# A change to a kernel

A Trainium2 kernel in Tile for eight cores. Each change is traced through the code before it is run; then its result is given, and at the end why.

## The inputs

From the reference program:

~~~python
D_MODEL = 1024
BATCH = 1
SEQ = 256
DEPTH = 2
HEAD_DIM = 64
MLA_HEADS = 4
MLA_Q_LORA = 256
MLA_KV_LORA = 128
MLA_NOPE = 64
MLA_ROPE = 32
MLA_V = 64
DIL_HEADS = 6
DIL_PATTERNS = ((128, 1), (512, 4), (2048, 16))
NSA_HEADS = 6
NSA_KV_GROUPS = 2
NSA_CMP_BLOCK = 32
NSA_CMP_STRIDE = 16
NSA_CMP_HIDDEN = 256
NSA_SEL_BLOCK = 64
NSA_TOP_N = 16
NSA_WINDOW = 512
Q_BLOCK = 128
MIX_WIDTH = (MLA_HEADS + DIL_HEADS + NSA_HEADS) * HEAD_DIM
D_FF = ((8 * D_MODEL // 3 + 255) // 256) * 256
ROPE_THETA = 10000.0
LN_EPS = 1e-5
RMS_EPS = 1e-6
NEG_INF = -1e30
FORCE_SCORE = 1e4
IN_SPLITS = (
    MLA_Q_LORA, MLA_KV_LORA, MLA_ROPE,
    DIL_HEADS * HEAD_DIM, DIL_HEADS * HEAD_DIM, DIL_HEADS * HEAD_DIM,
    NSA_HEADS * HEAD_DIM,
) + (NSA_KV_GROUPS * HEAD_DIM,) * 6 + (NSA_HEADS * 3,)
IN_WIDTH = sum(IN_SPLITS)
kernel_name = 'hybrid_mla_dilated_nsa_macaron_deepnorm'
_drawn_inputs = setup_float32
def setup_float32(seed: int = 0) -> dict:
    key = jax.random.key(0)
    k = jax.random.split(key, 14)
    beta = (8 * DEPTH) ** -0.25
    def nrm(kk, shape, scale):
        return jax.random.normal(kk, shape, jnp.float32) * scale
    return {
        'x': nrm(k[0], (BATCH, SEQ, D_MODEL), 1.0),
        'ffn_w_in': nrm(k[1], (DEPTH, 2, D_MODEL, 2 * D_FF), D_MODEL ** -0.5),
        'ffn_w_out': nrm(k[2], (DEPTH, 2, D_FF, D_MODEL), beta * D_FF ** -0.5),
        'ln_gain': 1.0 + nrm(k[3], (DEPTH, 3, D_MODEL), 0.02),
        'ln_bias': nrm(k[4], (DEPTH, 3, D_MODEL), 0.02),
        'w_in': nrm(k[5], (DEPTH, D_MODEL, IN_WIDTH), D_MODEL ** -0.5),
        'w_out': nrm(k[6], (DEPTH, MIX_WIDTH, D_MODEL), beta * MIX_WIDTH ** -0.5),
        'mla_q_norm': 1.0 + nrm(k[7], (DEPTH, MLA_Q_LORA), 0.02),
        'mla_kv_norm': 1.0 + nrm(k[8], (DEPTH, MLA_KV_LORA), 0.02),
        'mla_w_uq': nrm(k[9], (DEPTH, MLA_Q_LORA, MLA_HEADS * (MLA_NOPE + MLA_ROPE)), MLA_Q_LORA ** -0.5),
        'mla_w_ukv': nrm(k[10], (DEPTH, MLA_KV_LORA, MLA_HEADS * (MLA_NOPE + MLA_V)), MLA_KV_LORA ** -0.5),
        'nsa_cmp_pos': nrm(k[11], (DEPTH, 2, NSA_CMP_BLOCK, HEAD_DIM), 0.1),
        'nsa_cmp_w1': nrm(k[12], (DEPTH, 2, NSA_CMP_BLOCK * HEAD_DIM, NSA_CMP_HIDDEN),
                          (NSA_CMP_BLOCK * HEAD_DIM) ** -0.5),
        'nsa_cmp_w2': nrm(k[13], (DEPTH, 2, NSA_CMP_HIDDEN, HEAD_DIM), NSA_CMP_HIDDEN ** -0.5),
    }
def setup_float32(seed=0):
    import zlib
    import numpy as np
    out = dict(_drawn_inputs(seed))
    spreads = {}
    factors = {'mla_q_norm': 8.0, 'mla_kv_norm': 8.0, 'nsa_cmp_pos': 7.023}
    for name, (base, spread) in spreads.items():
        noise = np.random.default_rng([zlib.crc32(name.encode()), seed]).standard_normal(out[name].shape)
        drawn = base * np.exp(spread * noise) if base else spread * noise
        out[name] = __import__('jax').numpy.asarray(drawn.astype(out[name].dtype))
    for name, factor in factors.items():
        out[name] = (out[name] * factor).astype(out[name].dtype)
    return out
def setup_inputs():
    return {k: jnp.asarray(v).astype(jnp.bfloat16) for k, v in setup_float32(0).items()}
~~~

## The kernel

This version passes the check below. Parts that the changes do not touch are left out, as marked.

~~~python
import numpy as np
import ml_dtypes
import concourse.bass as bass
from concourse import mybir
BF = mybir.dt.bfloat16
F32 = mybir.dt.float32
H = mybir.dt.float16
ACT = mybir.ActivationFunctionType
OP = mybir.AluOpType
AX = mybir.AxisListType
ENG = mybir.EngineType
NC = 8
S = 256
D = 1024
T = 32
U = 16
# ... lines 17 to 29 left out
def _const_tables():
    r64 = np.zeros((128, 128), np.float32)
# ... lines 32 to 43 left out
    sel = np.zeros((128, 128), np.float32)
# ... lines 45 to 47 left out
    rr = np.zeros((128, 128), np.float32)
# ... lines 49 to 88 left out
def kernel(tc, ins, outs):
# ... lines 90 to 98 left out
    ):
        _body(tc, ins, outs, wp, fwp, ap_, one, pk, pp, pw)
def _body(tc, ins, outs, wp, fwp, ap_, one, pk, pp, pw):
    nc = tc.nc
    mm = nc.tensor.matmul
# ... lines 104 to 112 left out
    def after(later, earlier):
        tc.add_manual_dep(
            later.ins,
            earlier.ins.name,
            mybir.DependencyInfo(mybir.DependencyClass.Sync, mybir.DependencyReason.DATA),
            reason="bulk load behind an exchange",
        )
    def ps(dt=F32, w=512):
        return pp.tile([128, w], dt, name="ps", tag="ps")
# ... lines 122 to 127 left out
    def load_ffn(l, f, first=False):
# ... lines 129 to 134 left out
        for h in range(n):
            for c in range(2):
                insts.append(
# ... lines 138 to 145 left out
        insts.append(dma(out=wo[:, 0:2, :], in_=so[0:256, :].rearrange("(k p) f -> p k f", p=128)))
        insts.append(dma(out=wo[:96, 2, :], in_=so[256:352, :]))
        return (wi, wo), insts
    W = {}
    G = {}
# ... lines 151 to 166 left out
    r64, r32, sel, rr = (ct[:, i, :] for i in range(4))
# ... lines 168 to 171 left out
    def load_attn(l):
# ... lines 173 to 175 left out
        def ld(nm, c0, c1, n=2):
            t = wp.tile([128, 8, c1 - c0], BF, name=nm)
            q = 8 // n
            for h in range(n):
                insts.append(
                    dma(
                        out=t[:, q * h : q * h + q, :],
                        in_=wl[h * q * 128 : (h + 1) * q * 128, c0:c1].rearrange("(k p) f -> p k f", p=128),
                    )
                )
# ... lines 186 to 194 stand in the diff
        insts.append(dma(out=a["uk"][:], in_=ins["mla_w_ukv"][l]))
        a["uq"] = wp.tile([128, 2, 384], BF, name="uq")
        insts.append(dma(out=a["uq"][:], in_=ins["mla_w_uq"][l].rearrange("(k p) f -> p k f", p=128)))
        a["w2"] = wp.tile([64, 2, 4, 64], BF, name="w2")
        for v in range(2):
            insts.append(dma(out=a["w2"][:, v, :, :], in_=ins["nsa_cmp_w2"][l, v].rearrange("(q p) f -> p q f", p=64)))
        a["wo"] = wp.tile([128, 8, D], BF, name="awo")
        for h in range(4):
            insts.append(
# ... lines 204 to 209 left out
    A0, G["a0"] = load_attn(0)
    W[0, 1], G["f01"] = load_ffn(0, 1)
    eps_ln = wp.tile([128, 1], F32, name="eps_ln")
    eps_rms = wp.tile([128, 1], F32, name="eps_rms")
    nc.gpsimd.memset(eps_ln[:], 1e-5)
    nc.gpsimd.memset(eps_rms[:], 1e-6)
# ... lines 216 to 218 left out
    o1024, o128, o256, zeros = (ones[:, i, :] for i in range(4))
# ... lines 220 to 222 left out
    nc.vector.tensor_scalar(qident[:], ident, 0.25, None, op0=OP.mult)
    xT = [ap_.tile([128, 8, 8, U], H, name=f"xT{h}") for h in range(2)]
    def x_chunk(kq):
        p_ = ps(BF, 1024)
# ... lines 227 to 235 left out
        nc.scalar.copy(xT[1][:, :, 2 * kq : 2 * kq + 2, :], src[:, 1])
# ... lines 237 to 239 left out
    def warm(n):
        for _ in range(n):
            mm(w_[:], lhsT=warm_t[:, 0:128], rhs=warm_t[:], start=True, stop=True, skip_group_check=True)
    warm(14)
    class Exchange:
# ... lines 245 to 253 left out
        def send(self, i, src, pattern="R p f -> S p R f", kind="repeat"):
            self.inc[i] = self.cc.remote_dma_broadcast_einops(
                self.dsts[i], src, remote_sem=self.cc.sems[i], **{kind: pattern}
            )
        def wait(self, i):
            self.cc.wait_inc(self.cc.sems[i], self.inc[i], acquire=[self.dsts[i]])
    def ffn(W_, xT, xo, l, j, mode, first=None, mid=None):
# ... lines 261 to 264 left out
        def f1(h, m, ks):
            if (h, m) not in f:
                if first:
                    b = f[1 - h, m][0] if (1 - h, m) in f else ps()
                    f[h, m] = (b, 256 * h)
                else:
                    f[h, m] = (ps(), 0)
            b, o = f[h, m]
            m0, n = MT[m]
            for off in (0, 1):
                for k in ks:
                    mm(
# ... lines 277 to 281 left out
                        skip_group_check=True,
                    )
        def silu(h, m):
# ... lines 285 to 292 left out
            ev = nc.vector.tensor_tensor(hid[h, m][:n, :], sg[:n, :], u, op=OP.mult)
# ... lines 294 to 296 left out
        def f2(h, ms):
            if h not in y:
                y[h] = [ps(), ps()]
            for c in range(8):
                for m in ms:
                    n = MT[m][1]
                    mm(
# ... lines 304 to 308 left out
                        skip_group_check=True,
# ... lines 310 to 323 left out
        if mode == "attn":
            xb = ap_.tile([128, 8, T], H, name="xba")
            xl = ap_.tile([128, 8, T], H, name="xl")
            hv = lambda t, h: t[:, :, h * U : (h + 1) * U]
        else:
            xb = ap_.tile([128, 2, 8, U], H, name="xb")
            xl = None
# ... lines 331 to 340 left out
        with Exchange(*views) as ex:
# ... lines 342 to 352 left out
            if first:
# ... lines 354 to 372 left out
                ex.wait(0)
                ex.wait(1)
                warm(2)
                z = ps()
                for h in range(2):
                    for i in range(8):
                        mm(z[:, h * 128 : h * 128 + 128], lhsT=qident[:], rhs=rcv[h][:, i, :], start=(i == 0), stop=(i == 7))
                v = lambda t: t[:].rearrange("p c (h t) -> p h c t", h=2)
                gen = ln_full(z, xo_box[0], v(xb), l, j, v(xl))
# ... lines 382 to 385 left out
            else:
# ... lines 387 to 394 left out
                ex.wait(0)
# ... lines 396 to 402 left out
                ex.wait(1)
# ... lines 404 to 420 left out
                if mode != "attn":
                    ex.wait(2)
# ... lines 423 to 428 left out
                if mode != "attn":
                    ex.wait(3)
# ... lines 431 to 434 left out
        return new, xb, xl, dst if mode == "gather" else None, [hid["ev"]] + fev
    lnev = []
    def ln_full(z, xo, xb, l, j, want_lo=None):
        def hct(ap):
            return ap.rearrange("p (h c t) -> p h c t", h=2, t=U)
        zf = ap_.tile([128, 256], F32, name="zf")
        zz = ap_.tile([128, 4, 8, U], BF, name="zz")
        nc.vector.scalar_tensor_tensor(
            zf[:], xo[:].rearrange("p h c t -> p (h c t)"), ALPHA, z[:, 0:256], op0=OP.mult, op1=OP.add
        )
        flat = zz[:].rearrange("p a c t -> p (a c t)")
        nc.scalar.activation(flat[:, 256:512], zf[:], ACT.Square)
        nc.vector.tensor_copy(flat[:, 0:256], zf[:])
        st = ps()
        for c in range(8):
            mm(
                st[:, 0 : 4 * U].rearrange("p (a t) -> p a t", t=U),
# ... lines 452 to 457 left out
        def bc(ap):
            return ap.rearrange("p (h t) -> p h t", t=U).unsqueeze(2).broadcast_to([128, 2, 8, U])
        msq = ap_.tile([128, T], F32, name="msq")
        var = ap_.tile([128, T], F32, name="var")
# ... lines 462 to 470 stand in the diff
        gb = gains[:, i : i + 8].unsqueeze(1).unsqueeze(3).broadcast_to([128, 2, 8, U])
        bb = gains[:, 48 + i : 56 + i].unsqueeze(1).unsqueeze(3).broadcast_to([128, 2, 8, U])
        nc.vector.tensor_tensor(xc[:], xc[:], gb, op=OP.mult)
        nc.vector.tensor_tensor(xc[:], xc[:], bc(rstd[:]), op=OP.mult)
        lnev.append(nc.vector.tensor_tensor(xb, xc[:], bb, op=OP.add))
        yield
        xo_n = ap_.tile([128, 2, 8, U], F32, name="xo")
        nc.vector.tensor_tensor(xo_n[:], xc[:], bb, op=OP.add)
        if want_lo is not None:
            nc.vector.tensor_tensor(want_lo, xo_n[:], xb, op=OP.subtract)
        yield xo_n
    def ln_stages(z, xo, xo_n, xb, h, l, j, want_lo=None):
        zf = ap_.tile([128, 8, U], F32, name=f"zf{h}")
        zz = ap_.tile([128, 8, 2, U], BF, name=f"zz{h}")
        nc.vector.scalar_tensor_tensor(zf[:], xo[:, h], ALPHA, z(), op0=OP.mult, op1=OP.add)
        nc.scalar.activation(zz[:, :, 1, :], zf[:], ACT.Square)
        nc.vector.tensor_copy(zz[:, :, 0, :], zf[:])
        yield
        st = ps()
        for c in range(8):
            mm(
                st[:, 0 : 2 * U].rearrange("p (a t) -> p a t", t=U),
# ... lines 493 to 495 left out
                stop=(c == 7),
            )
        msq = ap_.tile([128, U], F32, name=f"msq{h}")
        var = ap_.tile([128, U], F32, name=f"var{h}")
# ... lines 500 to 508 stand in the diff
        gb = gains[:, i : i + 8].unsqueeze(2).broadcast_to([128, 8, U])
        bb = gains[:, 48 + i : 56 + i].unsqueeze(2).broadcast_to([128, 8, U])
        nc.vector.tensor_tensor(xc[:], xc[:], gb, op=OP.mult)
        yield
        nc.vector.tensor_tensor(xc[:], xc[:], rstd[:].unsqueeze(1).broadcast_to([128, 8, U]), op=OP.mult)
        lnev.append(nc.vector.tensor_tensor(xb, xc[:], bb, op=OP.add))
        yield
        nc.vector.tensor_tensor(xo_n[:, h], xc[:], bb, op=OP.add)
        if want_lo is not None:
            nc.vector.tensor_tensor(want_lo, xo_n[:, h], xb, op=OP.subtract)
        yield
    def ln_mid(z, xo, l, j):
        xb = ap_.tile([128, 2, 8, U], H, name="xb")
        dst = [ap_.tile([128, 8, 8, U], H, name=f"xT{h}") for h in range(2)]
        with Exchange(*[t[:].rearrange("p r c t -> p r (c t)") for t in dst]) as ex:
# ... lines 524 to 526 left out
            for h in range(2):
                ex.send(h, xb[:, h].rearrange("p c t -> p (c t)"))
# ... lines 529 to 531 left out
            ex.wait(0)
            ex.wait(1)
        return xo, dst
    def finish_out(xb, h):
        on = wp.tile([U, D], BF, name=f"on{h}", tag="wE" if h else "wD")
        for q in range(2):
            op_ = ps(H, 1024)
            for c in range(4):
                nc.tensor.transpose(op_[:U, c * 128 : (c + 1) * 128], xb[:, h, 4 * q + c, :], identh[:])
            (nc.scalar.copy if q else nc.vector.tensor_copy)(on[:, 512 * q : 512 * q + 512], op_[:U, 0:512])
        return on
    def proj(dst, wt, c0, x_, n=128):
        for k in range(8):
            mm(dst, lhsT=wt[:, k, c0 : c0 + n], rhs=x_[:, k, :], start=(k == 0), stop=(k == 7), skip_group_check=True)
    def proj2(dst, wt, c0, xs, n=128):
        for k in range(8):
            for i, x_ in enumerate(xs):
                mm(
                    dst,
                    lhsT=wt[:, k, c0 : c0 + n],
                    rhs=x_[:, k, :],
                    start=(k == 0 and i == 0),
                    stop=(k == 7 and i == 1),
                    skip_group_check=True,
                )
    def attention(l, a, xb, xl, evs):
        wA, wB, wC, wD, wE = (a[n] for n in ("wA", "wB", "wC", "wD", "wE"))
        def sl(b, i, n=1):
            return b[:, i * T : (i + n) * T]
        def s2(ap):
            return ap
        TB = one.tile([128, 8, T], H, name="TB")
        KB = one.tile([128, 5, 8, T], H, name="KB")
        VB = one.tile([128, 5, 8, T], H, name="VB")
        LB = one.tile([128, 4, 8, T], H, name="LB")
        CB = one.tile([64, 8, 32], H, name="CB")
        with Exchange(TB[:], KB[:], VB[:], LB[:], CB[:]) as ex:
            return attention_body(l, a, xb, xl, evs, wA, wB, wC, wD, wE, sl, s2, TB, KB, VB, LB, CB, ex)
    def attention_body(l, a, xb, xl, evs, wA, wB, wC, wD, wE, sl, s2, TB, KB, VB, LB, CB, ex):
        cst = {}
        kb_ = ps()
        proj(s2(sl(kb_, 3)), wC, 256, xb)
        proj(s2(sl(kb_, 4)), wC, 512, xb)
        for i in range(3):
            proj(s2(sl(kb_, i)), wB, i * 128, xb)
        n = 5 * T
        kbs = pk.tile([128, 7 * T], H, name="kbs")
        nc.scalar.copy(kbs[:, :n], kb_[:, :n])
# ... lines 580 to 594 stand in the diff
        nc.scalar.copy(g3[:], b1[:, 0 : 5 * T])
        ex.send(2, g3[:].rearrange("p (c t) -> p c t", t=T), "R p c t -> S p c R t")
        qb = ps()
        for i in range(3):
            proj(s2(sl(qb, 1 + i)), wD, i * 128, xb)
        for i in range(3):
            for k in range(8):
                for g in range(2):
                    mm(
                        s2(qb[64 * g : 64 * g + 64, (4 + i) * T : (5 + i) * T]),
# ... lines 605 to 608 left out
                        tile_position=(0, 64 * g),
                        skip_group_check=True,
                    )
        qraw = pk.tile([128, 7 * T], H, name="qraw")
        qr = pk.tile([128, 7 * T], H, name="qr")
        qt1 = pk.tile([128, 7 * T], F32, name="t1")
        qt2 = pk.tile([128, 7 * T], F32, name="t2")
# ... lines 616 to 689 stand in the diff
            for v in range(5):
                nc.tensor.transpose(
                    tp[:, v * 128 : (v + 1) * 128],
                    VB[:, v, 4 * h : 4 * h + 4, :].rearrange("p r t -> p (r t)"),
                    identh[:],
                )
# ... lines 696 to 716 stand in the diff
        kl = pk.tile([128, T], H, name="kl")
        qnh = pk.tile([128, 2, T], H, name="qnh")
        qnl = pk.tile([128, 2, T], H, name="qnl")
        qpl = pk.tile([128, T], H, name="qpl")
        uq = a["uq"]
        def q_latent():
# ... lines 723 to 735 stand in the diff
        def q_up():
            mq = cst["mq"] = ps()
            for k in range(2):
                for j, c_ in enumerate((cqh, cql)):
                    for h in range(4):
                        mm(
                            mq[32 * h : 32 * h + 32, 0:T],
                            lhsT=uq[:, k, h * 96 + 64 : h * 96 + 96],
# ... lines 744 to 746 left out
                            tile_position=(0, 32 * h),
                            skip_group_check=True,
                        )
            for i in range(2):
                for k in range(2):
                    for j, c_ in enumerate((cqh, cql)):
                        for e in range(2):
                            mm(
                                mq[64 * e : 64 * e + 64, (2 + i) * T : (3 + i) * T],
                                lhsT=uq[:, k, (2 * i + e) * 96 : (2 * i + e) * 96 + 64],
                                rhs=c_[:, k, :],
                                start=(k + j == 0),
                                stop=(k + j == 2),
                                tile_position=(0, 64 * e),
                                skip_group_check=True,
                            )
        def gates():
            nc.vector.tensor_scalar(gate[:], gate[:], 1.0, None, op0=OP.add)
        def q_copy():
            mq = cst["mq"]
            nc.vector.reciprocal(gate[:], gate[:])
            nc.scalar.copy(qraw[:, 0:T], mq[:, 0:T])
            nc.scalar.copy(qnh[:], mq[:, 2 * T : 4 * T].rearrange("p (i t) -> p i t", t=T))
        def q_rot():
            mq = cst["mq"]
            nc.vector.tensor_tensor(kl[:], mq[:, 0:T], qraw[:, 0:T], op=OP.subtract)
            nc.vector.tensor_tensor(
                qnl[:], mq[:, 2 * T : 4 * T].rearrange("p (i t) -> p i t", t=T), qnh[:], op=OP.subtract
            )
            nc.vector.tensor_tensor(qt1[:, 0:T], mq[:, 0:T], cosT[:, 0:T], op=OP.mult)
        def q_rot2():
            mq = cst["mq"]
            mm(mq[:, T : 2 * T], lhsT=r32, rhs=qraw[:, 0:T], start=True, stop=False, skip_group_check=True)
            mm(mq[:, T : 2 * T], lhsT=r32, rhs=kl[:], start=False, stop=True, skip_group_check=True)
        def q_tail():
            mq = cst["mq"]
            nc.vector.tensor_tensor(qt2[:, 0:T], mq[:, T : 2 * T], sinT[:, 0:T], op=OP.mult)
            nc.vector.tensor_tensor(qt1[:, 0:T], qt1[:, 0:T], qt2[:, 0:T], op=OP.add)
            nc.vector.tensor_copy(qr[:, 0:T], qt1[:, 0:T])
            nc.vector.tensor_tensor(qpl[:], qt1[:, 0:T], qr[:, 0:T], op=OP.subtract)
# ... lines 787 to 790 left out
        def compress():
            cps = cst["cps"] = ps()
            for j in range(16):
                mm(cps[0:64, 32:33], lhsT=a["w1"][:, j, :], rhs=posT[:, l, j : j + 1], start=(j == 0), stop=(j == 15), skip_group_check=True)
            for j in range(16):
                mm(
                    cps[0:64, 0:30].rearrange("p (g w) -> p g w", g=2),
                    lhsT=a["w1"][:, j, :],
                    rhs=T2[:, :, 2 * j : 2 * j + 16 * 14 + 1 : 16],
                    start=(j == 0),
                    stop=(j == 15),
                    skip_group_check=True,
                )
        def compress2():
            cps = cst["cps"]
            posb = pk.tile([64, 1], F32, name="posb")
            nc.vector.tensor_copy(posb[:], cps[0:64, 32:33])
            nc.vector.tensor_scalar(hz[:], cps[0:64, 0:30], posb[:], None, op0=OP.add)
            nc.vector.tensor_scalar(ht[:], hz[:], -1.0, 80.0, op0=OP.mult, op1=OP.min)
            nc.scalar.activation(ht[:], ht[:], ACT.Exp)
        def compress_tail():
            nc.vector.tensor_scalar(ht[:], ht[:], 1.0, None, op0=OP.add)
            nc.vector.reciprocal(ht[:], ht[:])
            evs.append(nc.vector.tensor_tensor(hsl[:, 0:30], ht[:], hz[:], op=OP.mult))
            ex.send(4, hsl[:])
        KNh = one.tile([128, 2, S], H, name="KNh")
        KNl = one.tile([128, 2, S], H, name="KNl")
# ... lines 818 to 823 stand in the diff
                    for e in range(2):
                        mm(
                            kp[64 * e : 64 * e + 64, i * S : (i + 1) * S].rearrange("p (r t) -> p r t", t=T),
                            lhsT=uk[:, (2 * i + e) * 128 : (2 * i + e) * 128 + 64],
# ... lines 828 to 830 left out
                            tile_position=(0, 64 * e),
                            skip_group_check=True,
                        )
            cst["kp"] = kp
        def mla_kh():
            kp = cst["kp"]
            for i in range(2):
                nc.scalar.copy(KNh[:, i, :], kp[:, i * S : (i + 1) * S])
        def mla_kl():
            for i in range(2):
                nc.vector.tensor_tensor(KNl[:, i, :], cst["kp"][:, i * S : (i + 1) * S], KNh[:, i, :], op=OP.subtract)
        def mla_v():
            vp = ps()
            for h in range(2):
                for j in range(2):
                    mm(
                        vp[:, h * S : (h + 1) * S].rearrange("p (a b) -> p a b", a=4),
# ... lines 848 to 851 left out
                        skip_group_check=True,
                    )
            cst["vp"] = vp
        def mla_vc():
            vp = cst["vp"]
            nc.scalar.copy(Vmh[:, 0, :], vp[:, 0:S])
            nc.vector.tensor_copy(Vmh[:, 1, :], vp[:, S : 2 * S])
        cst["kc"] = pk.tile([128, 32], H, name="kc")
        nc.gpsimd.memset(cst["kc"][:], 0.0)
        def cmp_kv():
            ex.wait(4)
            kcp = cst["kcp"] = ps()
            for q in range(4):
                for g in range(2):
                    mm(
# ... lines 867 to 871 left out
                        tile_position=(0, 64 * g),
                        skip_group_check=True,
                    )
            for g in range(2):
                for q in range(4):
                    mm(
# ... lines 878 to 882 left out
                        skip_group_check=True,
                    )
        def cmp_kv2():
            kcp = cst["kcp"]
            kc = cst["kc"]
            for g in range(2):
                nc.vector.tensor_scalar(
# ... lines 890 to 893 left out
                    op0=OP.mult,
                )
            vc = pk.tile([16, 2, 64], H, name="vc")
            nc.vector.tensor_copy(vc[:15], kcp[0:15, 64:192].rearrange("p (g d) -> p g d", g=2))
# ... lines 898 to 904 stand in the diff
                stop=False,
                tile_position=(0, 64 * (oh % 2)),
                skip_group_check=True,
            )
        def v3(sp, r0, rn):
            return sp[r0 : r0 + rn, 0:S].rearrange("p (r t) -> p r t", t=T)
        def mask_mm(sp, rows_, m, kk, w=S):
            mm(sp[:rows_, 0:w], lhsT=sel[:kk, :rows_], rhs=m[:kk, :], start=True, stop=False, skip_group_check=True)
        def make(rows_, scores, gcol, vsrc):
            d = {}
            def s_():
                d["sp"] = ps()
                scores(d["sp"])
            def m_():
                d["mx"] = pk.tile([128, 1], F32, name="mx")
                nc.vector.tensor_reduce(d["mx"][:rows_, :], d["sp"][:rows_, 0:S], axis=AX.X, op=OP.max, negate=True)
            def x_():
                d["E"] = pk.tile([128, S], H, name="E")
                d["ll"] = pk.tile([128, 1], F32, name="ll")
                nc.scalar.activation(
                    d["E"][:rows_, :],
                    d["sp"][:rows_, 0:S],
                    ACT.Exp,
                    bias=d["mx"][:rows_, :],
                    accum_out=d["ll"][:rows_, :],
                )
            def r_():
                nc.vector.reciprocal(d["ll"][:rows_, :], d["ll"][:rows_, :])
            def g_():
                d["dg"] = pk.tile([128, 128], H, name="dg")
                if gcol is None:
                    nc.gpsimd.tensor_scalar(
                        d["dg"][:rows_, :rows_], identh[:rows_, :rows_], d["ll"][:rows_, :], None, op0=OP.mult
                    )
                else:
                    nc.gpsimd.tensor_scalar(
# ... lines 941 to 943 left out
                        gate[:rows_, gcol : gcol + 1],
                        op0=OP.mult,
                        op1=OP.mult,
                    )
            def t_():
                d["tp"] = ps()
                for h in range(2):
                    mm(
# ... lines 952 to 956 left out
                        skip_group_check=True,
                    )
            def c_():
                d["PT"] = pk.tile([128, 2, 128], H, name="PT")
                nc.scalar.copy(d["PT"][:, :, :rows_], d["tp"][:, 0:256].rearrange("p (h r) -> p h r", h=2)[:, :, :rows_])
            def v_():
                for h in range(2):
                    for i, (vfn, oh) in enumerate(vsrc):
                        pv(oh, vfn(h), d["PT"][:, h, i * 32 : (i + 1) * 32])
            return dict(S=s_, M=m_, X=x_, R=r_, G=g_, T=t_, C=c_, V=v_)
        packs = []
        for h0, hn in ((0, 4), (4, 2)):
            def sc(sp, h0=h0, hn=hn):
                mask_mm(sp, 32 * hn, mdil, 128)
                for i in range(hn):
# ... lines 972 to 974 left out
                    mm(
                        v3(sp, 32 * i, 32),
                        lhsT=qr[p0 : p0 + 64, s * T : (s + 1) * T],
# ... lines 978 to 980 left out
                        tile_position=(p0, 32 * i),
                        skip_group_check=True,
                    )
            packs.append(
# ... lines 985 to 994 left out
        for br, ks, vs in ((1, 3, 3), (2, 4, 4)):
            for g in range(2):
                def sc(sp, g=g, ks=ks):
                    mask_mm(sp, 96, mcaus, 128)
                    mm(
# ... lines 1000 to 1004 left out
                        skip_group_check=True,
# ... lines 1006 to 1017 left out
        def cmp_pack():
            d = {}
            def s_():
                d["sp"] = ps()
                mask_mm(d["sp"], 96, mcmp, 32, 32)
                mm(
                    d["sp"][0:96, 0:32],
                    lhsT=qraw[:, 4 * T : 7 * T],
                    rhs=cst["kc"][:],
                    start=False,
                    stop=True,
                    skip_group_check=True,
                )
            def m_():
# ... lines 1032 to 1035 left out
                nc.vector.tensor_tensor(
                    d["E"][:], spv, d["mx"][:].unsqueeze(2).broadcast_to([96, 2, 15]), op=OP.subtract
                )
            def x_():
                nc.scalar.activation(d["E"][:], d["E"][:], ACT.Exp)
            def r_():
                ll = pk.tile([96, 2], F32, name="cll")
                nc.vector.tensor_tensor(
                    d["E"][:], d["E"][:], cmp01[:96].unsqueeze(1).broadcast_to([96, 2, 15]), op=OP.mult
                )
                nc.vector.tensor_reduce(ll[:], d["E"][:], axis=AX.X, op=OP.add)
                nc.vector.tensor_scalar(ll[:], ll[:], 1e-30, None, op0=OP.max)
                nc.vector.reciprocal(ll[:], ll[:])
                d["ll"] = ll
            def g_():
                ll = d["ll"]
                nc.vector.tensor_tensor(ll[:], ll[:], gate[:, 0:6:3], op=OP.mult)
                d["P"] = pk.tile([96, 2, 16], H, name="cP")
                nc.vector.tensor_tensor(
                    d["P"][:, :, 0:15], d["E"][:], ll[:].unsqueeze(2).broadcast_to([96, 2, 15]), op=OP.mult
                )
            def t_():
                d["tp"] = ps(H, 1024)
# ... lines 1059 to 1063 left out
            def v_():
                for g in range(2):
                    for j in range(3):
                        pv(10 + 3 * g + j, cst["vc"][:15, g, :], d["PT"][:15, g * 96 + j * 32 : g * 96 + j * 32 + 32])
            return dict(S=s_, M=m_, X=x_, R=r_, G=g_, T=t_, C=c_, V=v_)
        packs.append(cmp_pack())
        def sc(sp):
            mask_mm(sp, 128, mcaus, 128)
            for q_, k_ in ((qnh, KNh), (qnl, KNh), (qnh, KNl)):
                for h in range(4):
                    p0 = 64 * (h % 2)
                    mm(
                        sp[32 * h : 32 * h + 32, 0:S],
# ... lines 1077 to 1080 left out
                        tile_position=(p0, 32 * h),
                        skip_group_check=True,
                    )
            for n, (q_, ks) in enumerate(((qr, 2), (qpl, 2), (qr, 3))):
                for h in range(4):
                    mm(
                        v3(sp, 32 * h, 32),
                        lhsT=q_[32 * h : 32 * h + 32, 0:T],
                        rhs=LB[32 * h : 32 * h + 32, ks],
                        start=False,
                        stop=(n == 2 and h == 3),
                        tile_position=(32 * h, 32 * h),
# ... lines 1093 to 1111 stand in the diff
            yp = cst["yp"]
            for k in ks:
                for c in range(8):
                    mm(
                        yp[:, 0:256].rearrange("p (h c t) -> p c h t", h=2, t=U)[:, c],
                        lhsT=a["wo"][:, k, c * 128 : (c + 1) * 128],
                        rhs=ob[:, k, :],
                        start=(first and k == ks[0] and c == 0),
                        stop=(last and k == ks[-1]),
                        skip_group_check=True,
# ... lines 1122 to 1128 stand in the diff
            at(s - 3, "R")
            at(s - 3, "G")
            at(s - 1, "M")
            at(s - 4, "T")
            if s <= n:
# ... lines 1134 to 1136 left out
            for f_ in hooks.get(s, ()):
# ... lines 1138 to 1143 left out
        return cst["yp"]
    gains = wp.tile([128, 102], F32, name="gains")
    posT = wp.tile([128, 2, 16], BF, name="posT")
    cosT = wp.tile([128, 6 * T], F32, name="cosT")
    sinT = wp.tile([128, 6 * T], F32, name="sinT")
    cosQ = wp.tile([128, 7 * T], F32, name="cosQ")
    sinQ = wp.tile([128, 7 * T], F32, name="sinQ")
    def setup():
        p_ = ps(BF, 1024)
        nc.tensor.transpose(p_[:, 0:102], rows[:], ident[:102, :102])
        nc.tensor.transpose(p_[:, 128:160], posr[:], ident[:32, :32])
        nc.vector.tensor_copy(gains[:], p_[:, 0:102])
        nc.vector.tensor_scalar(gains[:, 96:100], gains[:, 96:100], 96.0 ** -0.5, None, op0=OP.mult)
        nc.vector.tensor_copy(posT[:], p_[:, 128:160].rearrange("p (l j) -> p l j", l=2))
        for dst, dq, off in ((cosT, cosQ, 0), (sinT, sinQ, 2 * T)):
            nc.gpsimd.tensor_copy(dst[:, 0:T], ftab[:, off : off + T])
            src = ftab[:, off + T : off + 2 * T].unsqueeze(1)
            nc.gpsimd.tensor_copy(
                dst[:, T : 6 * T].rearrange("p (s t) -> p s t", t=T), src.broadcast_to([128, 5, T])
            )
            nc.gpsimd.tensor_scalar(
                dq[:, T : 7 * T].rearrange("p (s t) -> p s t", t=T), src.broadcast_to([128, 6, T]), 0.125, None, op0=OP.mult
            )
    xo_box = []
    def own_x():
        p_ = ps(BF, 1024)
# ... lines 1170 to 1173 left out
        xo_box.append(t)
    a0 = G["a0"]
    def mid():
        own_x()
        setup()
    xo, xb, xl, _, ev = ffn(W[0, 0], xT, None, 0, 0, "attn", x_chunk, mid)
    after(a0[4], ev[0])
    after(a0[6], ev[2])
# ... lines 1182 to 1188 stand in the diff
    xo, xT = ln_mid(zfn, xo, 0, 1)
    after(a1[0], lnev[-1])
    n0 = len(lnev)
    xo, _, _, xT, ev = ffn(W[0, 1], xT, xo, 0, 2, "gather")
    after(a1[4], ev[1])
    after(a1[6], ev[2])
    after(a1[8], lnev[n0 + 1])
    W[1, 1], f11 = load_ffn(1, 1)
    xo, xb, xl, _, ev = ffn(W[1, 0], xT, xo, 1, 0, "attn")
    after(a1[13], ev[1])
    after(a1[14], ev[2])
    evs = []
    zfn = attention(1, A1, xb, xl, evs)
    after(a1[19], evs[1])
    after(a1[21], evs[2])
    xo, xT = ln_mid(zfn, xo, 1, 1)
    ffn(W[1, 1], xT, xo, 1, 2, "out")
~~~

## The check

Each version is built for the chip and then run in the instruction-level simulator with its race detector on. The run must end, and the outputs must be finite and agree with the reference within bounds. A version can fail by a data race, a semaphore race, a deadlock, NaN or inf, wrong values, a read of memory that it has not written, or a refusal by the build. The simulator fills memory that was never written with NaN and refuses most reads of bytes that still belong to an earlier tile. Tile gives a tile its slot at its first write; tiles of one tag take their slots in the order in which the code first writes them, while other ready work may be reordered; a deadlock over slots is found when the kernel is built. The race detector takes semaphore waits and drains, with what follows from them, as order. Queue order serves between TensorE's matmuls and transposes, except in the row-tile case below; on another engine it does not order a compute instruction's write after an earlier compute instruction's read, whatever the distance. It also counts as data races, when nothing orders them, two engines on one PSUM bank and 32-partition quadrant, reads included; two matmuls from different row tiles of one tiling mode into one bank and quadrant; and two Pool instructions in which different Q7 cores both read or both write the same 16 partitions, the cores being counted from each operand's start partition. A wait on an engine's compute instruction covers its earlier compute instructions. Most reads of SBUF or PSUM bytes last written under another tensor's name are refused, padding included.

## Change 1, to the kernel above

~~~diff
--- before.py
+++ after.py
@@ -186,9 +186,9 @@
             a[nm] = t
         ld("wC", 1952, 2738, 4)
         ld("wB", 800, 1568, 4)
-        ld("wA", 0, 416)
         ld("wD", 416, 800)
         ld("wE", 1568, 1952)
+        ld("wA", 0, 416)
         a["w1"] = wp.tile([128, 16, 64], BF, name="w1")
         insts.append(dma(out=a["w1"][:], in_=ins["nsa_cmp_w1"][l, 0].rearrange("(j p) f -> p j f", p=128)))
         a["uk"] = wp.tile([128, 512], BF, name="uk")
@@ -462,9 +462,9 @@
         rstd = ap_.tile([128, T], F32, name="rstd")
         xc = ap_.tile([128, 2, 8, U], F32, name="xc")
         nc.scalar.activation(msq[:], st[:, 0:T], ACT.Square)
-        nc.vector.tensor_tensor(xc[:], hct(zf[:]), bc(st[:, 0:T]), op=OP.subtract)
         nc.vector.scalar_tensor_tensor(var[:], msq[:], -1.0, st[:, T : 2 * T], op0=OP.mult, op1=OP.add)
         nc.vector.tensor_scalar(var[:], var[:], 0.0, None, op0=OP.max)
+        nc.vector.tensor_tensor(xc[:], hct(zf[:]), bc(st[:, 0:T]), op=OP.subtract)
         nc.scalar.activation(var[:], var[:], ACT.Ln, bias=eps_ln[:])
         nc.scalar.activation(rstd[:], var[:], ACT.Exp, scale=-0.5)
         i = (l * 3 + j) * 8
@@ -500,9 +500,9 @@
         rstd = ap_.tile([128, U], F32, name=f"rstd{h}")
         nc.scalar.activation(msq[:], st[:, 0:U], ACT.Square)
         xc = ap_.tile([128, 8, U], F32, name=f"xc{h}")
-        nc.vector.tensor_tensor(xc[:], zf[:], st[:, 0:U].unsqueeze(1).broadcast_to([128, 8, U]), op=OP.subtract)
         nc.vector.scalar_tensor_tensor(var[:], msq[:], -1.0, st[:, U : 2 * U], op0=OP.mult, op1=OP.add)
         nc.vector.tensor_scalar(var[:], var[:], 0.0, None, op0=OP.max)
+        nc.vector.tensor_tensor(xc[:], zf[:], st[:, 0:U].unsqueeze(1).broadcast_to([128, 8, U]), op=OP.subtract)
         nc.scalar.activation(var[:], var[:], ACT.Ln, bias=eps_ln[:])
         nc.scalar.activation(rstd[:], var[:], ACT.Exp, scale=-0.5)
         i = (l * 3 + j) * 8
@@ -580,15 +580,24 @@
         t1 = pk.tile([128, 7 * T], F32, name="t1")
         t2 = pk.tile([128, 7 * T], F32, name="t2")
         nc.vector.tensor_tensor(t1[:, :n], kb_[:, :n], cosT[:, T : 6 * T], op=OP.mult)
-        b1 = ps()
-        proj(s2(sl(b1, 3)), wC, 384, xb)
-        proj(s2(sl(b1, 4)), wC, 640, xb)
+        b0 = ps()
+        proj(s2(sl(b0, 0)), wC, 0, xb)
+        proj(s2(sl(b0, 1)), wC, 128, xb)
         rp = ps()
         mm(rp[:, :n], lhsT=r64, rhs=kbs[:, :n], start=True, stop=True, skip_group_check=True)
+        g0 = one.tile([128, 8, T], H, name="g0")
+        nc.scalar.copy(
+            g0[:].rearrange("p (q v) t -> p v q t", v=2),
+            b0[:, 0 : 2 * T].rearrange("p (v t) -> p v t", v=2).unsqueeze(2).broadcast_to([128, 2, 4, T]),
+        )
         g1 = one.tile([128, 5 * T], H, name="g1")
         nc.vector.tensor_tensor(t2[:, :n], rp[:, :n], sinT[:, T : 6 * T], op=OP.mult)
         evs.append(nc.vector.tensor_tensor(g1[:], t1[:, :n], t2[:, :n], op=OP.add))
         ex.send(1, g1[:].rearrange("p (c t) -> p c t", t=T), "R p c t -> S p c R t")
+        ex.send(0, g0[:], "R p S f -> S p R f", "rearrange")
+        b1 = ps()
+        proj(s2(sl(b1, 3)), wC, 384, xb)
+        proj(s2(sl(b1, 4)), wC, 640, xb)
         for i in range(3):
             proj(s2(sl(b1, i)), wB, 384 + i * 128, xb)
         g3 = one.tile([128, 5 * T], H, name="g3")
@@ -616,74 +625,91 @@
         qrp = ps()
         nc.scalar.copy(qraw[:, T : 7 * T], qb[:, T : 7 * T])
         nc.vector.tensor_tensor(qt1[:, T : 7 * T], qb[:, T : 7 * T], cosQ[:, T : 7 * T], op=OP.mult)
-        lat = ps()
-        proj2(s2(sl(lat, 0)), wA, 256, (xb, xl))
-        kr = ps()
-        proj2(s2(kr[0:32, 0:T]), wA, 384, (xb, xl), 32)
+        mm(qrp[:, T : 7 * T], lhsT=r64, rhs=qraw[:, T : 7 * T], start=True, stop=True, skip_group_check=True)
+        nc.vector.tensor_tensor(qt2[:, T : 7 * T], qrp[:, T : 7 * T], sinQ[:, T : 7 * T], op=OP.mult)
+        nc.vector.tensor_tensor(qr[:, T : 7 * T], qt1[:, T : 7 * T], qt2[:, T : 7 * T], op=OP.add)
+        ex.wait(1)
         sq = pk.tile([128, 3 * T], H, name="sq")
-        nc.scalar.activation(sq[:, 0:T], lat[:, 0:T], ACT.Square)
         kph = pk.tile([32, 2, T], H, name="kph")
-        nc.vector.tensor_copy(kph[:, 0, :], kr[0:32, 0:T])
-        nc.vector.tensor_tensor(kph[:, 1, :], kr[0:32, 0:T], kph[:, 0, :], op=OP.subtract)
-        b0 = ps()
-        proj(s2(sl(b0, 0)), wC, 0, xb)
-        proj(s2(sl(b0, 1)), wC, 128, xb)
-        g0 = one.tile([128, 8, T], H, name="g0")
-        nc.scalar.copy(
-            g0[:].rearrange("p (q v) t -> p v q t", v=2),
-            b0[:, 0 : 2 * T].rearrange("p (v t) -> p v t", v=2).unsqueeze(2).broadcast_to([128, 2, 4, T]),
-        )
-        ex.send(0, g0[:], "R p S f -> S p R f", "rearrange")
-        mm(lat[:, T : 2 * T], lhsT=o128, rhs=sq[:, 0:T], start=True, stop=True, skip_group_check=True)
-        for i in range(2):
-            mm(kr[:, T : 2 * T], lhsT=sel[0:32, :], rhs=kph[:, i, :], start=(i == 0), stop=(i == 1), skip_group_check=True)
-        for i in range(2):
-            mm(kr[:, 2 * T : 3 * T], lhsT=rr[0:32, :], rhs=kph[:, i, :], start=(i == 0), stop=(i == 1), skip_group_check=True)
         rs = pk.tile([128, 2 * T], F32, name="rs")
-        nc.scalar.activation(rs[:, 0:T], lat[:, T : 2 * T], ACT.Ln, bias=eps_rms[:])
-        nc.scalar.activation(rs[:, 0:T], rs[:, 0:T], ACT.Exp, scale=-0.5)
         g2 = one.tile([128, 4 * T], H, name="g2")
         u1 = pk.tile([128, T], F32, name="u1")
         u2 = pk.tile([128, T], F32, name="u2")
         cn = pk.tile([128, 3, T], F32, name="cn")
-        nc.vector.tensor_tensor(u1[:], kr[:, T : 2 * T], cosT[:, 0:T], op=OP.mult)
-        nc.vector.tensor_tensor(u2[:], kr[:, 2 * T : 3 * T], sinT[:, 0:T], op=OP.mult)
-        nc.vector.scalar_tensor_tensor(
-            cn[:, 0, :], lat[:, 0:T], gains[:, 100 + l : 101 + l], rs[:, 0:T], op0=OP.mult, op1=OP.mult
-        )
-        nc.vector.tensor_tensor(u1[:], u1[:], u2[:], op=OP.add)
-        nc.vector.tensor_copy(g2[:, 0:T], cn[:, 0, :])
-        nc.vector.tensor_copy(g2[:, 2 * T : 3 * T], u1[:])
-        nc.vector.tensor_tensor(g2[:, T : 2 * T], cn[:, 0, :], g2[:, 0:T], op=OP.subtract)
-        evs.append(nc.vector.tensor_tensor(g2[:, 3 * T : 4 * T], u1[:], g2[:, 2 * T : 3 * T], op=OP.subtract))
-        ex.wait(1)
-        ex.send(3, g2[:].rearrange("p (c t) -> p c t", t=T), "R p c t -> S p c R t")
-        ex.wait(2)
-        ex.wait(0)
-        ex.wait(3)
-        mm(qrp[:, T : 7 * T], lhsT=r64, rhs=qraw[:, T : 7 * T], start=True, stop=True, skip_group_check=True)
-        nc.vector.tensor_tensor(qt2[:, T : 7 * T], qrp[:, T : 7 * T], sinQ[:, T : 7 * T], op=OP.mult)
-        nc.vector.tensor_tensor(qr[:, T : 7 * T], qt1[:, T : 7 * T], qt2[:, T : 7 * T], op=OP.add)
-        latq = ps()
-        for k in range(8):
-            for j in range(3):
+        def lat_kr():
+            lat = cst["lat"] = ps()
+            proj2(s2(sl(lat, 0)), wA, 256, (xb, xl))
+            kr = cst["kr"] = ps()
+            proj2(s2(kr[0:32, 0:T]), wA, 384, (xb, xl), 32)
+            nc.scalar.activation(sq[:, 0:T], lat[:, 0:T], ACT.Square)
+            nc.vector.tensor_copy(kph[:, 0, :], kr[0:32, 0:T])
+            nc.vector.tensor_tensor(kph[:, 1, :], kr[0:32, 0:T], kph[:, 0, :], op=OP.subtract)
+        def lat_mid():
+            lat, kr = cst["lat"], cst["kr"]
+            mm(lat[:, T : 2 * T], lhsT=o128, rhs=sq[:, 0:T], start=True, stop=True, skip_group_check=True)
+            for j, r_ in ((1, sel), (2, rr)):
+                for i in range(2):
+                    mm(
+                        kr[:, j * T : (j + 1) * T],
+                        lhsT=r_[0:32, :],
+                        rhs=kph[:, i, :],
+                        start=(i == 0),
+                        stop=(i == 1),
+                        skip_group_check=True,
+                    )
+            nc.scalar.activation(rs[:, 0:T], lat[:, T : 2 * T], ACT.Ln, bias=eps_rms[:])
+            nc.scalar.activation(rs[:, 0:T], rs[:, 0:T], ACT.Exp, scale=-0.5)
+        def lat_tail():
+            lat, kr = cst["lat"], cst["kr"]
+            nc.vector.tensor_tensor(u1[:], kr[:, T : 2 * T], cosT[:, 0:T], op=OP.mult)
+            nc.vector.tensor_tensor(u2[:], kr[:, 2 * T : 3 * T], sinT[:, 0:T], op=OP.mult)
+            nc.vector.scalar_tensor_tensor(
+                cn[:, 0, :], lat[:, 0:T], gains[:, 100 + l : 101 + l], rs[:, 0:T], op0=OP.mult, op1=OP.mult
+            )
+            nc.vector.tensor_tensor(u1[:], u1[:], u2[:], op=OP.add)
+            nc.vector.tensor_copy(g2[:, 0:T], cn[:, 0, :])
+            nc.vector.tensor_copy(g2[:, 2 * T : 3 * T], u1[:])
+            nc.vector.tensor_tensor(g2[:, T : 2 * T], cn[:, 0, :], g2[:, 0:T], op=OP.subtract)
+            evs.append(nc.vector.tensor_tensor(g2[:, 3 * T : 4 * T], u1[:], g2[:, 2 * T : 3 * T], op=OP.subtract))
+            ex.send(3, g2[:].rearrange("p (c t) -> p c t", t=T), "R p c t -> S p c R t")
+        def gate_proj():
+            latq = cst["latq"] = ps()
+            for k in range(8):
+                for j in range(3):
+                    mm(
+                        latq[32 * j : 32 * j + 32, 4 * T : 4 * T + 6].rearrange("p (g b) -> p g b", g=2),
+                        lhsT=xb[:, k, :],
+                        rhs=wC[:, k, 768:786].rearrange("p (g j b) -> p j g b", g=2, j=3)[:, j],
+                        start=(k == 0),
+                        stop=(k == 7),
+                        tile_position=(0, 32 * j),
+                        skip_group_check=True,
+                    )
+        def qlat_proj():
+            latq = cst["latq"]
+            proj2(s2(sl(latq, 0)), wA, 0, (xb, xl))
+            proj2(s2(sl(latq, 1)), wA, 128, (xb, xl))
+            nc.scalar.activation(sq[:, T : 3 * T], latq[:, 0 : 2 * T], ACT.Square)
+        def qlat_mid():
+            latq = cst["latq"]
+            for i in range(2):
                 mm(
-                    latq[32 * j : 32 * j + 32, 4 * T : 4 * T + 6].rearrange("p (g b) -> p g b", g=2),
-                    lhsT=xb[:, k, :],
-                    rhs=wC[:, k, 768:786].rearrange("p (g j b) -> p j g b", g=2, j=3)[:, j],
-                    start=(k == 0),
-                    stop=(k == 7),
-                    tile_position=(0, 32 * j),
+                    latq[:, 2 * T : 3 * T],
+                    lhsT=o256,
+                    rhs=sq[:, (1 + i) * T : (2 + i) * T],
+                    start=(i == 0),
+                    stop=(i == 1),
                     skip_group_check=True,
                 )
-        proj2(s2(sl(latq, 0)), wA, 0, (xb, xl))
-        proj2(s2(sl(latq, 1)), wA, 128, (xb, xl))
-        nc.scalar.activation(sq[:, T : 3 * T], latq[:, 0 : 2 * T], ACT.Square)
+            nc.scalar.activation(rs[:, T : 2 * T], latq[:, 2 * T : 3 * T], ACT.Ln, bias=eps_rms[:])
+            nc.scalar.activation(rs[:, T : 2 * T], rs[:, T : 2 * T], ACT.Exp, scale=-0.5)
         T2 = one.tile([128, 2, S], H, name="T2")
-        for g in range(2):
-            tb = TB[64 * g : 64 * g + 64].rearrange("p r t -> p (r t)")
-            nc.vector.tensor_copy(T2[0:64, g, :], tb)
-            nc.scalar.copy(T2[64:128, g, 0 : S - 1], tb[:, 1:S])
+        def raw2():
+            ex.wait(0)
+            for g in range(2):
+                tb = TB[64 * g : 64 * g + 64].rearrange("p r t -> p (r t)")
+                nc.vector.tensor_copy(T2[0:64, g, :], tb)
+                nc.gpsimd.tensor_copy(T2[64:128, g, 0 : S - 1], tb[:, 1:S])
         Vn = one.tile([128, 2, 5, 128], H, name="Vn")
         def vnat(h):
             tp = ps(H, 1024)
@@ -696,21 +722,21 @@
             src = tp[:, 0:640].rearrange("p (v d) -> p v d", v=5)
             nc.scalar.copy(Vn[:, h, 0:3, :], src[:, 0:3])
             nc.vector.tensor_copy(Vn[:, h, 3:5, :], src[:, 3:5])
-        vnat(0)
-        for i in range(2):
+        def vnat0():
+            ex.wait(2)
+            vnat(0)
+        def vnat1():
+            vnat(1)
+        def zero_o():
+            cst["oT"] = ps()
             mm(
-                latq[:, 2 * T : 3 * T],
-                lhsT=o256,
-                rhs=sq[:, (1 + i) * T : (2 + i) * T],
-                start=(i == 0),
-                stop=(i == 1),
+                cst["oT"][:, 0 : 8 * T],
+                lhsT=zeros,
+                rhs=xb[:].rearrange("p c t -> p (c t)"),
+                start=True,
+                stop=False,
                 skip_group_check=True,
             )
-        nc.scalar.activation(rs[:, T : 2 * T], latq[:, 2 * T : 3 * T], ACT.Ln, bias=eps_rms[:])
-        nc.scalar.activation(rs[:, T : 2 * T], rs[:, T : 2 * T], ACT.Exp, scale=-0.5)
-        vnat(1)
-        oT = ps()
-        mm(oT[:, 0 : 8 * T], lhsT=zeros, rhs=xb[:].rearrange("p c t -> p (c t)"), start=True, stop=False, skip_group_check=True)
         cqh = pk.tile([128, 2, T], H, name="cqh")
         cql = pk.tile([128, 2, T], H, name="cql")
         gate = pk.tile([96, 6], F32, name="gate")
@@ -723,13 +749,13 @@
             for i in range(2):
                 nc.vector.scalar_tensor_tensor(
                     cn[:, 1 + i, :],
-                    latq[:, i * T : (1 + i) * T],
+                    cst["latq"][:, i * T : (1 + i) * T],
                     gains[:, 96 + 2 * l + i : 97 + 2 * l + i],
                     rs[:, T : 2 * T],
                     op0=OP.mult,
                     op1=OP.mult,
                 )
-            nc.vector.tensor_scalar(gate[:], latq[:96, 4 * T : 4 * T + 6], -1.0, 80.0, op0=OP.mult, op1=OP.min)
+            nc.vector.tensor_scalar(gate[:], cst["latq"][:96, 4 * T : 4 * T + 6], -1.0, 80.0, op0=OP.mult, op1=OP.min)
             nc.vector.tensor_copy(cqh[:], cn[:, 1:3, :])
             nc.vector.tensor_tensor(cql[:], cn[:, 1:3, :], cqh[:], op=OP.subtract)
             nc.scalar.activation(gate[:], gate[:], ACT.Exp)
@@ -818,6 +844,7 @@
         Vmh = one.tile([128, 2, S], H, name="Vmh")
         uk = a["uk"]
         def mla_k():
+            ex.wait(3)
             kp = ps()
             for i in range(2):
                 for j in range(2):
@@ -898,7 +925,7 @@
             cst["vc"] = vc
         def pv(oh, lhsT, rhs, start=False):
             mm(
-                oT[64 * (oh % 2) : 64 * (oh % 2) + 64, (oh // 2) * T : (oh // 2 + 1) * T],
+                cst["oT"][64 * (oh % 2) : 64 * (oh % 2) + 64, (oh // 2) * T : (oh // 2 + 1) * T],
                 lhsT=lhsT,
                 rhs=rhs,
                 start=False,
@@ -1093,19 +1120,38 @@
                         skip_group_check=True,
                     )
         packs.append(make(128, sc, None, [((lambda a_, h=h: Vmh[:, a_, h * 64 : (h + 1) * 64]), h) for h in range(4)]))
-        hooks = {
-            0: (q_latent, compress),
-            1: (q_up, gates, compress2),
-            2: (compress_tail, q_copy, mla_k),
-            3: (q_rot, mla_kh, mla_v),
-            4: (q_rot2, mla_kl, cmp_kv, cmp_kv2),
-            5: (q_tail, mla_vc),
-        }
-        packs = [packs[i] for i in (0, 1, 2, 3, 4, 6, 7, 5)]
+        if l == 0:
+            hooks = {
+                0: (gate_proj,),
+                1: (raw2, vnat0),
+                2: (vnat1,),
+                3: (lat_kr,),
+                4: (lat_mid, qlat_proj),
+                5: (lat_tail, qlat_mid, compress, zero_o),
+                6: (compress2, q_latent),
+                7: (compress_tail, q_up, gates),
+                8: (q_copy, mla_k, q_rot),
+                9: (mla_kh, q_rot2, mla_kl, q_tail, mla_v, cmp_kv),
+                10: (cmp_kv2, mla_vc),
+            }
+            order = (0, 1, 2, 3, 4, 5, None, None, None, None, 7, 6)
+        else:
+            hooks = {
+                0: (lat_kr, gate_proj),
+                1: (lat_mid, qlat_proj, raw2),
+                2: (lat_tail, compress, qlat_mid),
+                3: (compress2, q_latent, vnat0),
+                4: (compress_tail, q_up, gates, vnat1),
+                5: (q_copy, mla_k, q_rot, zero_o),
+                6: (mla_kh, q_rot2, mla_kl, q_tail, mla_v),
+                7: (cmp_kv, cmp_kv2, mla_vc),
+            }
+            order = (0, 1, 2, 3, 4, 5, None, 7, 6)
+        packs = [None if i is None else packs[i] for i in order]
         n = len(packs)
         ob = one.tile([128, 8, T], H, name="ob")
         def wout(k0, k1):
-            (nc.vector.tensor_copy)(ob[:, k0:k1, :], oT[:, k0 * T : k1 * T].rearrange("p (k t) -> p k t", t=T))
+            (nc.vector.tensor_copy)(ob[:, k0:k1, :], cst["oT"][:, k0 * T : k1 * T].rearrange("p (k t) -> p k t", t=T))
         def wmm(ks, first, last):
             if first:
                 cst["yp"] = ps()
@@ -1122,7 +1168,7 @@
                     )
         for s in range(n + 6):
             def at(i, st_):
-                if 0 <= i < n:
+                if 0 <= i < n and packs[i]:
                     packs[i][st_]()
             at(s, "S")
             at(s - 6, "V")
@@ -1182,7 +1228,7 @@
     W[1, 0], f10 = load_ffn(1, 0)
     evs = []
     zfn = attention(0, A0, xb, xl, evs)
-    after(a0[14], evs[0])
+    after(a0[12], evs[0])
     after(a0[19], evs[1])
     after(a0[21], evs[2])
     A1, a1 = load_attn(1)
~~~

### Trace

1. The hunks in order.
 - Load order: `wA` moves behind `wD` and `wE`, so the `insts` numbers shift.
 - `ln_full` and `ln_stages`: the `xc` subtraction moves below the `var` clamp.
 - Key part: `b0`, `g0` and send 0 move ahead of `b1`.
 - Latent part: `lat_kr`, `lat_mid`, `lat_tail`, `gate_proj`, `qlat_proj`, `qlat_mid`, `raw2`, `vnat0`, `vnat1` and `zero_o` become functions run by hooks. The T2 upper half goes from ScalarE to GpSimd.
 - `q_latent` and `pv` take `latq` and `oT` from `cst`. `mla_k` gains `ex.wait(3)`.
 - New per-layer `hooks` and `order`, with `None` packs. `at` skips them.
 - `after(a0[14], evs[0])` becomes `after(a0[12], evs[0])`.

2. Load numbering. `wC` takes 0–3 and `wB` 4–7. Each remaining weight takes two: now `wD` 8–9, `wE` 10–11, `wA` 12–13, then `w1` 14, `uk` 15, `uq` 16, `w2` 17–18, `wo` 19–22. `a0[12]` is therefore the first half of `wA`, held behind the `g1` add. That add needs `kb_`, `rp` and the tables, fed by `wC` and `wB` but not by `wA`. The `evs` entries stay `g1`, `g2`, `hsl` on both layers, as `lat_tail` precedes `compress_tail`. No cycle comes from these edges.

3. Layer norm. Does moving `xc` lose an operand? `xc` reads `zf` and `st`, and neither is rewritten between the two places. The first later reader is the gain multiply, still below. Only the order of independent work changes.

4. Sends and waits. Old waits were 1, 2, 0, 3 in the body. Now 1 stays in the body, 0 goes to `raw2`, 2 to `vnat0`, 3 to `mla_k`, and 4 stays in `cmp_kv`.
 - KB readers begin at s=0, after `ex.wait(1)`.
 - VB is read only inside `vnat`, after `ex.wait(2)`.
 - TB is read by `raw2`, below its own wait.
 - LB: send 3 is in `lat_tail` (layer 0 hook 5, layer 1 hook 2), and wait 3 is in `mla_k` (hook 8, hook 5). The MLA scores run at s=10 and s=7.
 - CB: send 4 is in `compress_tail` (7 and 4), wait 4 in `cmp_kv` (9 and 7).
 Each wait follows its send and precedes its reader.

5. T2 on GpSimd. `nc.gpsimd.tensor_copy(T2[64:128, g, 0 : S - 1], tb[:, 1:S])` touches SBUF only, so the PSUM restriction does not apply. Both trips write from partition 64, hence the same core for each 16 partitions. The reads are 0–63 for g=0 and 64–127 for g=1. Is column 255 of the upper half needed? The largest column `compress` reads is 2·15 + 16·14 = 254, which is written. This closes on that index.

6. `oT`. `zero_o` runs in hook 5 on both layers and the first `V` is `at(s - 6, "V")` at s=6. The zero matmul with `start=True` covers 8·T = 256 columns of one bank, and all `pv` calls follow it with `start=False`. The Trainium skill's PSUM page says that a matmul without the first flag accumulates where the bit is set, so the sums begin from zero.

7. Other producers. `T2` comes at 1 (both layers) and `compress` at 5 and 2. `kc` and `vc` come from `cmp_kv2` at 10 and 7, and the compressed pack's scores run at 11 and 8. `KNh`, `KNl`, `qpl` and `qr[:, 0:T]` come in hooks 9 and 6, ahead of MLA at 10 and 7. `Vn` is complete by 2 and 4, ahead of s=6. These close.

8. `gate`. Its writers, in order, are `q_latent` (scaled copy, then Exp), `gates` (plus 1) and `q_copy` (`nc.vector.reciprocal(gate[:], gate[:])`). Its readers are `g_` in packs whose `gcol` is set, through `gate[:rows_, gcol : gcol + 1]`, and the compressed pack. Which packs set `gcol`? Their `make` arguments are left out. Eight packs exist: 0–1 dilated, 2–5 the two NSA branches by two groups, 6 compressed, 7 MLA (passed `None`). `gate` is [96, 6], the NSA packs have 96 rows, and `latq` lays six columns out as group by branch. The compressed pack takes columns 0 and 3. Columns 1, 2, 4 and 5 can serve only branches 1 and 2, which are packs 2–5. The dilated packs are larger than or unrelated to that layout.

9. Is `gate` final at the first `G` of pack 2? The loop runs `at(s - 3, "G")` above `for f_ in hooks.get(s, ())`. Pack 2 is at position 2 in both new orders, so its `G` comes at s=5, before hook 5. In the old table `q_latent`, `gates` and `q_copy` ran in hooks 0, 1 and 2, well ahead.

10. Layer 0 by hand. Hook 0 runs only `gate_proj`, which writes PSUM `latq`, not `gate`. Hooks 1 to 4 do not touch `gate`. At s=5 the `G` of pack 2 reads `gate`. `q_latent` first writes it in hook 6, `gates` adds 1 in hook 7 and `q_copy` inverts in hook 8. Packs 2 and 3 have their `G` at s=5 and 6, both before hook 6, so they read a tile nobody has written. Pack 4 at s=7 reads the bare exponential. Pack 5 at s=8 reads one plus it, still ahead of the reciprocal. Dependencies follow code order, so the later writes are ordered after these reads and cannot supply them.

11. Layer 1. `q_latent` is in hook 3, `gates` in hook 4 and `q_copy` in hook 5. Pack 2's `G` at s=5 precedes hook 5, so it multiplies by 1+exp instead of its reciprocal. Packs 3 to 5 get the right value. That alone would give wrong numbers, but it is met later.

12. Remaining places. PSUM slots: at s=5 on layer 0 the score banks, `lat`, `kr`, `latq` and the transposes come to about eight. The pool size and the lines placing `X` and `C` are left out. `X` and `C` of older packs do not depend on the newer tiles, so no slot cycle shows. The lines calling `wout` are left out as well. The last pack is now compressed, writing heads 10–15 (k 5–7), where the old last one wrote 13–15, so an early split would matter; nothing printed decides it.

13. Weighing. The read of `gate` at s=5 of layer 0 is fixed by code order and holds on every schedule. It precedes the layer 1 value fault and any output comparison. The forecast is failure by a read of a tile never written. A smaller possibility is that the builder rejects or stalls on a tile with no slot at its first read, since a slot comes only with the first write, or that the failure shows as NaN.

Verdict before the run: it reads memory that it has not written, or goes out of bounds (chance of passing: 4 in 100).

### Result

The version read memory that it had not written, or went out of bounds.

~~~text
concourse.bass_interp.WorkerFailure: Worker process crashed during simulation: 1 (exit code 1), 2 (exit code 1), 3 (exit code 1), 4 (exit code 1), 5 (exit code 1), 6 (exit code 1), 7 (exit code 1), 8 (exit code 1)
Worker 1 raised RuntimeError: Attempt to read data for sbuf tensor gate_766 (id: 102) accessed memory that's uninitialized
(The other workers' errors are in this exception's `raised`, and on stderr.)
~~~

## Trying a fix

Step 10 found this fault: worker 1's message names `gate_766` (id 102), the tile that pack 2's `G` reads at s=5 on layer 0. With the pack orders and the order of stages and hooks kept, a repair must finish the whole chain by hook 4 on both layers, which also mends step 11's early read.

~~~diff
--- before.py
+++ after.py
@@ -756,8 +756,6 @@
                     op1=OP.mult,
                 )
-            nc.vector.tensor_scalar(gate[:], cst["latq"][:96, 4 * T : 4 * T + 6], -1.0, 80.0, op0=OP.mult, op1=OP.min)
             nc.vector.tensor_copy(cqh[:], cn[:, 1:3, :])
             nc.vector.tensor_tensor(cql[:], cn[:, 1:3, :], cqh[:], op=OP.subtract)
-            nc.scalar.activation(gate[:], gate[:], ACT.Exp)
         def q_up():
             mq = cst["mq"] = ps()
@@ -788,8 +786,10 @@
                             )
         def gates():
+            nc.vector.tensor_scalar(gate[:], cst["latq"][:96, 4 * T : 4 * T + 6], -1.0, 80.0, op0=OP.mult, op1=OP.min)
+            nc.scalar.activation(gate[:], gate[:], ACT.Exp)
             nc.vector.tensor_scalar(gate[:], gate[:], 1.0, None, op0=OP.add)
+            nc.vector.reciprocal(gate[:], gate[:])
         def q_copy():
             mq = cst["mq"]
-            nc.vector.reciprocal(gate[:], gate[:])
             nc.scalar.copy(qraw[:, 0:T], mq[:, 0:T])
             nc.scalar.copy(qnh[:], mq[:, 2 * T : 4 * T].rearrange("p (i t) -> p i t", t=T))
@@ -1124,5 +1124,5 @@
             hooks = {
                 0: (gate_proj,),
-                1: (raw2, vnat0),
+                1: (gates, raw2, vnat0),
                 2: (vnat1,),
                 3: (lat_kr,),
@@ -1130,5 +1130,5 @@
                 5: (lat_tail, qlat_mid, compress, zero_o),
                 6: (compress2, q_latent),
-                7: (compress_tail, q_up, gates),
+                7: (compress_tail, q_up),
                 8: (q_copy, mla_k, q_rot),
                 9: (mla_kh, q_rot2, mla_kl, q_tail, mla_v, cmp_kv),
@@ -1139,8 +1139,8 @@
             hooks = {
                 0: (lat_kr, gate_proj),
-                1: (lat_mid, qlat_proj, raw2),
+                1: (gates, lat_mid, qlat_proj, raw2),
                 2: (lat_tail, compress, qlat_mid),
                 3: (compress2, q_latent, vnat0),
-                4: (compress_tail, q_up, gates, vnat1),
+                4: (compress_tail, q_up, vnat1),
                 5: (q_copy, mla_k, q_rot, zero_o),
                 6: (mla_kh, q_rot2, mla_kl, q_tail, mla_v),
~~~

`gate_proj` runs in hook 0 and `gates` now in hook 1, before the first gated `G` at s=5 on either layer. No new tile and no later use of `latq` arises, so slot counts stay. The risk is a fault that the crash hid: the compressed pack is now last and writes k 5 to 7, while the calls of `wout` are left out. An early copy of k 5 would give wrong values. A pass is somewhat likelier. Chance of passing: 62 in 100.

The patched version passed the check.

The pass confirms that with `gates` in hook 1 of both tables each gated `G` reads a finished gate; the patched version was not run on a chip. The patch cures the fault. The late gate work moves to hook 1 from hooks 6 to 8 on layer 0 and from hooks 3 to 5 on layer 1. By code order any hook from 1 to 4 after `gate_proj` would also finish the gate ahead of the reads. Layer 1's repair was not tested alone, and the forecast's `wout` risk was a guess.

## Why change 1 failed

The rule that decides is the simulator's: most reads of bytes never written are refused, this one among them; and in Tile a write later in code order cannot supply an earlier read. Before the change, hooks 0, 1 and 2 finished the gate ahead of s=5. On a chip (not run) the code would scale probabilities by whatever bytes lay there: harm, not a checker's objection alone.

The trace in hindsight. The forecast was right. Step 10 decided it, and its count of trips and hooks holds.

Step 8 rested on left-out `make` arguments when it assigned `gcol` to packs 2–5; the message supports that some such pack reads the gate before hook 6. Step 12 estimated the bank count and left the `wout` calls open. The bank doubt closes because a deadlock over slots is found at the build, and this version was built. The `wout` doubt closes for the simulator because the patched version keeps both orders and passes. Step 13's doubt about the builder closes too: the failure came in simulation.

Step 11's second fault (layer 1, pack 2 reading 1+exp) was real in the code but never showed in a run. The patched version lacks it, having `gates` with its reciprocal in hook 1.

When work is moved into per-step hooks, list every tile that a pipeline stage reads and check that the last writer of the part it reads is issued before that stage, counting whether hooks come before or after stages within a trip and for each layer's table.
